# A change to a kernel

A Trainium2 kernel in Tile for eight cores. Each change is traced through the code before it is run; then its result is given, and at the end why.

## The inputs

From the reference program:

~~~python
D_MODEL = 1024
BATCH = 1
SEQ = 256
DEPTH = 2
CTX_LEN = 256
GRID_W = 64
EPS = 1e-6
GLA_HEADS = 4
GLA_DK = 128
GLA_DV = 256
GLA_LR = 16
GLA_TAU = 16.0
GLA_CHUNK = 64
ROPE_BASE = 10000.0
NA_HEADS = 8
NA_HD = 64
WIN_R = 8
WIN_C = 16
N_EXPERTS = 16
N_GROUPS = 4
EXPERTS_PER_GROUP = N_EXPERTS // N_GROUPS
TOP_K = 2
D_FF_EXPERT = 1024
MOE_BLOCK = 128
GLA_QK = GLA_HEADS * GLA_DK
GLA_V = GLA_HEADS * GLA_DV
NA_W = NA_HEADS * NA_HD
IN_SIZES = (GLA_QK, GLA_QK, GLA_V, GLA_V, 2 * GLA_LR, NA_W, NA_W, NA_W, D_MODEL, D_MODEL)
IN_COLS = sum(IN_SIZES)
kernel_name = 'hybrid_gla_natten_moe_prefix_dit'
_drawn_inputs = setup_float32
def setup_float32(seed: int = 0) -> dict:
    key = jax.random.key(0)
    ks = jax.random.split(key, 24)
    D = D_MODEL
    def nrm(k, shape, s):
        return jax.random.normal(k, shape, jnp.float32) * s
    return {
        'x': nrm(ks[0], (BATCH, SEQ, D), 1.0),
        'c': nrm(ks[1], (BATCH, D), 1.0),
        'ctx': nrm(ks[2], (BATCH, CTX_LEN, D), 1.0),
        'c_ctx': nrm(ks[3], (D,), 1.0),
        'w_ada': nrm(ks[4], (DEPTH, D, 6 * D), 0.5 * D ** -0.5),
        'b_ada': nrm(ks[5], (DEPTH, 6 * D), 0.01),
        'norm1_w': 1.0 + nrm(ks[6], (DEPTH, D), 0.05),
        'norm2_w': 1.0 + nrm(ks[7], (DEPTH, D), 0.05),
        'w_in': nrm(ks[8], (DEPTH, D, IN_COLS), D ** -0.5),
        'w_gk_up': nrm(ks[9], (DEPTH, 2, GLA_LR, GLA_QK), GLA_LR ** -0.5),
        'b_gk': nrm(ks[10], (DEPTH, 2, GLA_QK), 0.1),
        'gla_norm_w': 1.0 + nrm(ks[11], (DEPTH, GLA_DV), 0.05),
        'rpb': nrm(ks[12], (DEPTH, NA_HEADS, 2 * WIN_R - 1, 2 * WIN_C - 1), 0.1),
        'w_bo_gla': nrm(ks[13], (DEPTH, GLA_V, D), GLA_V ** -0.5),
        'w_bo_na': nrm(ks[14], (DEPTH, NA_W, D), NA_W ** -0.5),
        'w_out': nrm(ks[15], (DEPTH, D, D), D ** -0.5),
        'w_router': nrm(ks[16], (D, N_EXPERTS), D ** -0.5),
        'b_router': nrm(ks[17], (N_EXPERTS,), 0.01),
        'w1': nrm(ks[18], (DEPTH, N_EXPERTS, D, D_FF_EXPERT), D ** -0.5),
        'w3': nrm(ks[19], (DEPTH, N_EXPERTS, D, D_FF_EXPERT), D ** -0.5),
        'w2': nrm(ks[20], (DEPTH, N_EXPERTS, D_FF_EXPERT, D), D_FF_EXPERT ** -0.5),
        'final_norm_w': 1.0 + nrm(ks[21], (D,), 0.05),
    }
def setup_float32(seed=0):
    import zlib
    import numpy as np
    out = dict(_drawn_inputs(seed))
    spreads = {}
    factors = {'b_gk': 3.409, 'rpb': 17.163, 'gla_norm_w': 3.23}
    for name, (base, spread) in spreads.items():
        noise = np.random.default_rng([zlib.crc32(name.encode()), seed]).standard_normal(out[name].shape)
        drawn = base * np.exp(spread * noise) if base else spread * noise
        out[name] = __import__('jax').numpy.asarray(drawn.astype(out[name].dtype))
    for name, factor in factors.items():
        out[name] = (out[name] * factor).astype(out[name].dtype)
    return out
def setup_inputs():
    return {k: jnp.asarray(v).astype(jnp.bfloat16) for k, v in setup_float32(0).items()}
~~~

## The kernel

This version passes the check below. Parts that the changes do not touch are left out, as marked.

~~~python
import numpy as np
import ml_dtypes
import concourse.bass as bass
from concourse import mybir
from concourse.kernels.custom_comms.mesh import (
    tile_mesh_allgather_device,
    tile_mesh_alltoall_device,
)
F32 = mybir.dt.float32
BF = mybir.dt.bfloat16
U32 = mybir.dt.uint32
I32 = mybir.dt.int32
ACT = mybir.ActivationFunctionType
OP = mybir.AluOpType
AX = mybir.AxisListType
GROUPS = [list(range(8))]
EPS = 1e-6
ALL8 = ("core_a", "core_b", "hbm")
CAP = (128, 96)
LR, QO, KO, NQ, NK, GO, GA, GB, VO, NV, WC = 0, 32, 160, 288, 352, 416, 544, 672, 800, 928, 992
def input_shard_spec():
    return {
        "w1": (None, ALL8, None, None),
        "w3": (None, ALL8, None, None),
        "w2": (None, ALL8, None, None),
        "rpb": (None, ALL8, None, None),
        "w_ada": (None, None, ALL8),
        "b_ada": (None, ALL8),
    }
def _consts():
    bf = ml_dtypes.bfloat16
    i = np.arange(128)
    ident = np.eye(128)
    perm = np.zeros((128, 128))
    for d in range(128):
        base, o = d - d % 64, d % 64
        if o < 32:
            perm[base + o + 32, d] = -1.0
        else:
            perm[base + o - 32, d] = 1.0
    same = (i[:, None] // 64) == (i[None] // 64)
    le = i[:, None] <= i[None]
    ge = i[:, None] >= i[None]
    lt = i[:, None] < i[None]
    gt = i[:, None] > i[None]
    tri = np.concatenate([same & le, same & gt, same & ge, same & lt], 1) / 16.0
    gmask = np.concatenate([same & le, same & ge], 1)
    ones = np.ones((128, 128))
# ... lines 49 to 60 left out
    namask = np.where(ok, 0.0, -1e30)
    iota = np.broadcast_to(np.arange(128)[None], (128, 128))
    parts = [ident, perm, tri, gmask, ones, slt64, slt32, cos, sin, namask, iota]
    names = ["ident", "perm", "tri", "gmask", "ones", "slt64", "slt32", "cos", "sin", "namask", "iota"]
    off, o = {}, 0
    for n, p in zip(names, parts):
# ... lines 67 to 69 left out
def kernel(tc, ins, outs, dbg=None):
# ... lines 71 to 77 left out
    with ExitStack() as es:
# ... lines 79 to 81 left out
        pa = es.enter_context(tc.sbuf_pool(name="pa", bufs=1))
        pp = es.enter_context(tc.psum_pool(name="pp", bufs=4))
        pd = es.enter_context(tc.tile_pool(name="pd", bufs=1, space=bass.MemoryType.DRAM))
        bank = dict(alt=True, n=0)
        def PS(dt=F32, tag=None):
            if tag is None:
                tag = "ps"
                if bank["alt"]:
                    tag = ("ps", "pu")[bank["n"] % 2]
                    bank["n"] += 1
            return pp.tile([128, 512 if dt == F32 else 1024], dt, name=tag, tag=tag)
        last_mm = [None]
        def mm(o, l, r, start, stop, **kw):
            last_mm[0] = nc.tensor.matmul(o, l, r, start=start, stop=stop, **kw)
        def tr(o, i, ident):
            last_mm[0] = nc.tensor.transpose(o, i, ident)
        def warm(n):
            gate = last_mm[0]
            ps = PS()
            with tc.issue_after(gate.ins):
                for _ in range(n):
                    mm(ps[:], wz[:, 0:128], wz[:], True, True, skip_group_check=True)
        def tt(o, a, b, op, eng=None):
            (eng or nc.vector).tensor_tensor(o, a, b, op)
        def act(o, i, f, **kw):
            nc.scalar.activation(o, i, f, **kw)
        def after(dma, gate):
            if gate is not None:
                tc.add_manual_dep(dma.ins, gate.ins.name,
                                  mybir.DependencyInfo(mybir.DependencyClass.Sync, mybir.DependencyReason.DATA),
                                  reason="pace")
        def load(dst, src, gate=None):
            after(nc.sync.dma_start(out=dst, in_=src), gate)
        vrow = pc.tile([72, 128], BF, name="vrow")
        for o, src in (
            (56, ins["c"][0].rearrange("(j p) -> j p", p=128)),
            (64, ins["c_ctx"].rearrange("(j p) -> j p", p=128)),
# ... lines 119 to 123 left out
        ):
            nc.scalar.dma_start(out=vrow[o : o + src.shape[0], :], in_=src)
        CO = pc.tile([128, cdata.shape[1]], BF, name="CO")
        nc.sync.dma_start(out=CO[:, 0:128], in_=cdram[:, 0:128])
        def K(n):
            a, b = coff[n]
            return CO[:, a:b]
        wada = [pe_.tile([128, 8, 768], BF, name="wada", tag="W") for _ in range(2)]
        def load_wada(l, gate=None):
            src = ins["w_ada"][l].rearrange("(k p) c -> p k c", p=128)
            load(wada[l][:, 0:4], src[:, 0:4], gate)
            load(wada[l][:, 4:8], src[:, 4:8], gate)
        def load_win(l, gate=None):
            w = pe_.tile([128, 8, WC], BF, name="win", tag="W")
            src = ins["w_in"][l].rearrange("(k p) c -> p k c", p=128)
            for dst, off, n in (
                (LR, 3072, 32),
                (KO, 512 + head * 128, 128),
                (QO, head * 128, 128),
                (VO, 1024 + pid * 128, 128),
                (NV, 4128 + pid * 64, 64),
                (NQ, 3104 + pid * 64, 64),
                (NK, 3616 + pid * 64, 64),
                (GO, 2048 + pid * 128, 128),
                (GA, 4640 + pid * 128, 128),
                (GB, 5664 + pid * 128, 128),
            ):
                load(w[:, :, dst : dst + n], src[:, :, bass.ds(off, n)], gate)
            return w
        t7 = pa.tile([64, 14, 128], BF, name="t7", tag="prt")
        nc.vector.memset(t7[:], 0.0)
        for l in range(2):
            nc.gpsimd.dma_start(out=t7[:, l * 7 : l * 7 + 7, 48:79], in_=ins["rpb"][l, 0, 4:11, :].partition_broadcast(64))
        dr = pd.tile([14, 64, 128], BF, name="skew")
        nc.gpsimd.dma_start(out=dr[:].rearrange("r c j -> c r j"), in_=t7[:])
        nb = [pc.tile([128, 2, 256], BF, name="nb%d" % l) for l in range(2)]
        def load_nb(l, eng):
            base = dr[:]
            for rq in range(4):
                src = bass.AP(base.tensor, base.offset + (l * 7 + 3 - rq) * 8192 + 63, [[127, 64], [8192, 4], [1, 64]])
                p0 = (rq % 2) * 64
                eng.dma_start(out=nb[l][p0 : p0 + 64, rq // 2, :].rearrange("p (a b) -> p a b", a=4), in_=src)
        load_wada(0)
        xt = pa.tile([128, 4, 1024], BF, name="xt", tag="A")
# ... lines 168 to 171 left out
        for l in range(2):
            w = pc.tile([33, 256], BF, name="wgk%d" % l)
# ... lines 174 to 180 left out
        def load_merge(l, gate=None):
            wbg = pe_.tile([128, 8, 1024], BF, name="wbg", tag="W")
            load(wbg[:], ins["w_bo_gla"][l].rearrange("(k p) c -> p k c", p=128), gate)
            wo = pe_.tile([128, 8, 1024], BF, name="wo", tag="W")
            load(wo[:], ins["w_out"][l].rearrange("(k p) c -> p k c", p=128), gate)
            return wbg, wo
        def load_wbn(l, gate=None):
            wbn = pw.tile([128, 4, 1024], BF, name="wbn", tag="wbn")
            load(wbn[:], ins["w_bo_na"][l].rearrange("(k p) c -> p k c", p=128), gate)
            return wbn
        def load_expert(l, e, n, gate=None):
            w = pe_.tile([128, 8, 1024], BF, name="e" + n, tag="W")
            src = ins[n][l, e].rearrange("(k p) c -> p k c", p=128)
            load(w[:, 0:4], src[:, 0:4], gate)
            load(w[:, 4:8], src[:, 4:8], gate)
            return w
        exp_w = [[{}, {}], [{}, {}]]
# ... lines 198 to 200 left out
        wz = pc.tile([128, 512], BF, name="wz")
        nc.vector.memset(wz[:], 0.0)
        epsb = pc.tile([128, 1], F32, name="epsb")
        nc.vector.memset(epsb[:], EPS)
        oneb = pc.tile([128, 1], F32, name="oneb")
        nc.vector.memset(oneb[:], 1.0)
        ident = K("ident")
        id32 = pc.tile([128, 128], F32, name="id32")
        nc.gpsimd.tensor_copy(id32[:], ident)
        pv = PS(BF)
        tr(pv[:, 0:72], vrow[:], ident[0:72, 0:72])
        vec = pc.tile([128, 72], F32, name="vec")
        nc.vector.tensor_copy(vec[:], pv[:, 0:72])
        ce = pc.tile([128, 16], F32, name="ce")
        cflat = vec[:, 56:72]
        act(ce[:], cflat, ACT.Exp, scale=-1.0)
        nc.vector.tensor_scalar(ce[:], ce[:], 1.0, None, OP.add)
        nc.vector.reciprocal(ce[:], ce[:])
        sc = pc.tile([128, 8, 2], BF, name="sc")
        tt(sc[:].rearrange("p k v -> p v k"), ce[:].rearrange("p (v k) -> p v k", v=2), cflat.rearrange("p (v k) -> p v k", v=2), OP.mult)
        gates = {}
        def ada(l):
# ... lines 223 to 226 left out
            m = pa.tile([128, 12], F32, name="modm", tag="modm%d" % l)
            gates["m%d" % l] = nc.vector.tensor_tensor(m[:].rearrange("p (j v) -> p j v", v=2), ps[:, 0:12].rearrange("p (j v) -> p j v", v=2),
               vec[:, l * 6 : l * 6 + 6].unsqueeze(2).to_broadcast([128, 6, 2]), OP.add)
            g = pc.tile([128, 8, 12], F32, name="mods%d" % l)
            tile_mesh_allgather_device(tc, g[:], m[:], "R P F -> S P R F", replica_groups=GROUPS)
            M = g[:].rearrange("p r (j v) -> p (r j) v", v=2)
            A = []
            for mi, vo in ((1, 12 + l * 8), (4, 28 + l * 8)):
                a = pc.tile([128, 8, 2], F32, name="A%d_%d" % (l, mi))
                nc.vector.scalar_tensor_tensor(a[:], M[:, mi * 8 : mi * 8 + 8, :], 1.0,
                                               vec[:, vo : vo + 8].unsqueeze(2).to_broadcast([128, 8, 2]), OP.add, OP.mult)
                A.append(a)
            sh = lambda mi: M[:, mi * 8 : mi * 8 + 8, :]
            return dict(A1=A[0][:], B1=sh(0), G1=sh(2), A2=A[1][:], B2=sh(3), G2=sh(5))
        mod = [ada(0), None]
        gnr = pc.tile([2, 128], BF, name="gnr")
        nc.sync.dma_start(out=gnr[:], in_=ins["gla_norm_w"][:, bass.ds((pid % 2) * 128, 128)])
        win.append(load_win(0, gates["m0"]))
        load_nb(0, nc.gpsimd)
        load_nb(1, nc.gpsimd)
        xo = pc.tile([64, 1024], BF, name="xo")
        nc.sync.dma_start(out=xo[0:32, :], in_=ins["x"][0, bass.ds(pid * 32, 32), :])
        nc.sync.dma_start(out=xo[32:64, :], in_=ins["ctx"][0, bass.ds(pid * 32, 32), :])
        gnt = pc.tile([128, 2], F32, name="gnt")
        gnws = [gnt[:, l : l + 1] for l in range(2)]
        load_wada(1)
        wr = pc.tile([128, 8, 16], BF, name="wr")
        nc.sync.dma_start(out=wr[:], in_=ins["w_router"].rearrange("(k p) e -> p k e", p=128))
        br = pc.tile([128, 16], BF, name="br")
# ... lines 256 to 259 left out
        ss = pc.tile([128, 4], F32, name="ss")
        junk = pa.tile([128, 1024], BF, name="junk", tag="az")
        junk2 = pa.tile([128, 1024], BF, name="junk2", tag="sg")
        for i in range(4):
            if i % 2 == 0:
                act(junk[:], xt[:, i, :], ACT.Square, accum_out=ss[:, i : i + 1])
            else:
                nc.vector.scalar_tensor_tensor(junk2[:], xt[:, i, :], 1.0, xt[:, i, :], OP.mult, OP.mult, accum_out=ss[:, i : i + 1])
        rs = pc.tile([128, 4], F32, name="rs")
# ... lines 269 to 274 left out
        hx = pa.tile([128, 8, 512], BF, name="hx", tag="B")
        for t in range(2):
            for kk in range(2):
# ... lines 278 to 282 left out
                for k4 in range(4):
                    k = kk * 4 + k4
                    o, s = hx[:, k, t * 256 : t * 256 + 256], ps[:, k4 * 256 : k4 * 256 + 256]
                    a, b = mod[0]["A1"][:, k, t : t + 1], mod[0]["B1"][:, k, t : t + 1]
                    if k4 % 2 == 0 and kk != 1 - t or k4 == 0:
                        act(o, s, ACT.Identity, scale=a, bias=b)
                    else:
                        nc.vector.tensor_scalar(o, s, a, b, OP.mult, OP.add)
        def bc(ap, nt):
            T = nt // 32
            return ap[:, :, 0:T].unsqueeze(3).to_broadcast([128, 8, T, 32])
        def v4(ap):
            return ap.rearrange("p k (t j) -> p k t j", j=32)
        def colnorm(xin, nt, name):
            sq = pa.tile([128, 8, 64], BF, name="sq", tag="sq")
            for hf in range(2):
                act(sq[:, 4 * hf : 4 * hf + 4, 0:nt], xin[:, 4 * hf : 4 * hf + 4], ACT.Square)
            ps = PS()
            for k in range(8):
                mm(ps[:, 0:nt], K("ones"), sq[:, k, 0:nt], k == 0, k == 7)
            r = pa.tile([128, 64], F32, name="rstd", tag="rstd")
            act(r[:, 0:nt], ps[:, 0:nt], ACT.Ln, scale=1.0 / 1024, bias=epsb[:])
            act(r[:, 0:nt], r[:, 0:nt], ACT.Exp, scale=-0.5)
            return r[:, 0:nt].unsqueeze(1).to_broadcast([128, 8, nt])
        hxall = None
        for l in range(2):
            ctx_out = l == 0
            C = CAP[l]
            nt = 64 if ctx_out else 32
            NO = 512 if ctx_out else 256
            W = win[l]
# ... lines 314 to 316 left out
            else:
                def mov(k, n, H=hxall):
                    a = H[:, k // 4, :, k % 4, :].rearrange("p r (t j) -> p t r j", j=32)
                    return a if n == 512 else a[:, 0]
                hxn = pa.tile([128, 8, 512], BF, name="hx", tag="B")
                for k in range(8):
                    src = hxall[:, k // 4, :, k % 4, :].rearrange("p r (t j) -> p t r j", j=32)
                    for t in range(2):
                        dst = hxn[:, k, t * 256 : t * 256 + 256].rearrange("p (r j) -> p r j", j=32)
                        if k % 4 == 3:
                            nc.gpsimd.tensor_copy(dst, src[:, t])
                        else:
                            nc.vector.tensor_copy(dst, src[:, t])
                stat = lambda k, i: hxn[:, k, i * 128 : i * 128 + 128]
            def proj(o, col, m, n):
                for k in range(8):
                    oo = o if (l == 0) else (o.rearrange("p (t r j) -> p t r j", t=2, r=8) if n == 512 else o.rearrange("p (r j) -> p r j", r=8))
                    mm(oo, W[:, k, col : col + m], mov(k, n), k == 0, k == 7)
            tt(nb[l][:], nb[l][:], K("namask").unsqueeze(1).to_broadcast([128, 2, 256]), OP.add, nc.gpsimd)
            bank['alt'] = False
            ps = PS()
            proj(ps[0:32, 0:512], LR, 32, 512)
            lrT = pa.tile([33, 512], BF, name="lrT", tag="lrT")
            nc.gpsimd.memset(lrT[32:33, :], 1.0)
            gate = nc.vector.tensor_copy(lrT[0:32, :], ps[0:32, 0:512])
            if l == 1:
                merge_w.append(load_merge(1, gate))
                exp_w[1][0]["w1"] = load_expert(1, 0, "w1", gate)
            logg = pa.tile([128, 4, 2, 128], BF, name="logg", tag="logg")
            for g in range(2):
# ... lines 347 to 350 left out
                az = pa.tile([128, 512], F32, name="az", tag=("az", "sg")[g])
# ... lines 352 to 360 left out
            qk = pa.tile([128, 4, 256], BF, name="qk", tag="qk")
# ... lines 362 to 366 left out
            T = NO // 256
            act(qk[:, 0 : 2 * T : 2, :] if T == 2 else qk[:, 0:1, :], ps[:, 0:NO].rearrange("p (t c) -> p t c", t=T), ACT.Copy, scale=128.0 ** -0.5)
            Eb, Ec, En, dec = [], [], [], []
            E6 = pa.tile([128, 6, 4, 128], BF, name="E6", tag="E6")
            Q6 = pa.tile([128, 6, 512], BF, name="Q6", tag="Q6")
            for d in range(2):
                eb, ec, en = E6[:, d], E6[:, 2 + d], E6[:, 4 + d]
                dc = pa.tile([128, 4, 2], F32, name="dc", tag="dc%d" % d)
                for g in range(2):
                    ps = PS()
                    pv_ = ps[:].rearrange("p (i b t) -> p i b t", i=2, b=2)
                    for i in range(2):
                        mm(ps[:, i * 256 : i * 256 + 256], logg[:, g * 2 + i, d, :],
                           CO[:, coff["tri"][0] + d * 256 : coff["tri"][0] + d * 256 + 256], True, True)
                    sl = slice(g * 2, g * 2 + 2)
                    act(ec[:, sl, :], pv_[:, :, 1, :], ACT.Exp)
                    if ctx_out or g == 0:
                        act(eb[:, sl, :], pv_[:, :, 0, :], ACT.Exp)
                        act(en[:, sl, :], pv_[:, :, 1, :], ACT.Exp, scale=-1.0)
                    e0 = 63 if d == 0 else 0
                    act(dc[:, sl, :], pv_[:, :, 0, e0 : e0 + 65 : 64], ACT.Exp)
                Eb.append(eb); Ec.append(ec); En.append(en); dec.append(dc)
# ... lines 389 to 391 left out
            t1 = pa.tile([128, 512], BF, name="t1", tag="og")
            t2 = pa.tile([128, 512], BF, name="t2", tag="mT")
            v2 = lambda a: a.rearrange("p (a c) -> p a c", a=2)
            tt(v2(t1[:]), qk[:, 0:2, :], K("cos").unsqueeze(1).to_broadcast([128, 2, 256]), OP.mult)
            tt(v2(t2[:]), v2(ps[:]), K("sin").unsqueeze(1).to_broadcast([128, 2, 256]), OP.mult)
            tt(qkx, t1[:], t2[:], OP.add)
            q_ = lambda: qk[:, 0 : 2 * T : 2, :] if T == 2 else qk[:, 0:1, :]
            k_ = lambda: qk[:, 1:4:2, :]
            vt = pa.tile([128, 4, 192], BF, name="vt", tag="vt")
            for i in range(4):
# ... lines 402 to 404 left out
                if i % 2:
                    act(vt[:, i, :], ps[:, 0:192], ACT.Copy)
                else:
                    nc.vector.tensor_copy(vt[:, i, :], ps[:, 0:192])
            qe, q2, ke, kd = [], [], [], []
            NT = NO // 128
            for d in range(2):
                a = Q6[:, 0 + d]
                tt(a.rearrange("p (t c) -> p t c", t=2), k_(), Ec[d].rearrange("p (t i) c -> p t (i c)", t=2), OP.mult)
                ke.append(a)
                a = Q6[:, 2 + d]
                tt(a[:, 0:NO].rearrange("p (t c) -> p t c", t=T), q_(), En[d][:, 0:NT].rearrange("p (t i) c -> p t (i c)", t=T), OP.mult)
                q2.append(a)
                a = Q6[:, 4 + d]
                tt(a[:, 0:NO].rearrange("p (t c) -> p t c", t=T), q_(), Eb[d][:, 0:NT].rearrange("p (t i) c -> p t (i c)", t=T), OP.mult)
                qe.append(a)
            snd = pa.tile([128, 8, 5, nt], BF, name="snd", tag="C")
            nc.gpsimd.memset(snd[64:128, :, 4, :], 0.0)
            def tosnd(slot, p=128):
                return snd[0:p, :, slot, 0:nt].rearrange("p r (t j) -> p t r j", j=32)
            def fromps(ps, p=128):
                return ps.rearrange("p (t r j) -> p t r j", r=8, j=32)
            def copy_t(eng_act, slot, src, p=128):
                for t in range(T):
                    o = tosnd(slot, p)[:, t]
                    s = fromps(src)[:, t]
                    if eng_act:
                        act(o, s, ACT.Copy)
                    else:
                        nc.vector.tensor_copy(o, s)
            kdt = pa.tile([128, 2, 4, 128], BF, name="kdt", tag="kdt")
# ... lines 436 to 442 left out
            Sbt = pa.tile([128, 16, 128], BF, name="Sbt", tag="Sbt")
# ... lines 444 to 450 left out
            for s in range(7):
                for d in range(2):
                    c = order[d][s]
                    u = us[d][c % 2][:, (c // 2) * 128 : (c // 2) * 128 + 128]
                    Sn = pa.tile([128, 128], F32, name="S", tag="S%d%d" % (d, s % 2))
                    if s == 0:
                        act(Sn[:], u, ACT.Copy)
                    else:
                        nc.vector.scalar_tensor_tensor(Sn[:], S32[d][:], dec[d][:, c // 2, c % 2 : c % 2 + 1], u, OP.mult, OP.add)
                    S32[d] = Sn
                    nxt = order[d][s + 1]
                    if ctx_out or nxt < 4:
                        b = Sbt[:, d * 8 + nxt]
                        nc.gpsimd.tensor_copy(b, S32[d][:])
                        Sb[d][nxt] = b
            atm = []
            for d in range(2):
# ... lines 468 to 470 left out
                a = pa.tile([128, 512], BF, name="atm", tag="atm%d" % d)
# ... lines 472 to 474 left out
            nq = pa.tile([64, 512], BF, name="nq", tag="nq")
            nk = pa.tile([64, 512], BF, name="nk", tag="nk")
# ... lines 477 to 481 left out
            def gate_(slot, col):
                ps = PS()
                proj(ps[:, 0:NO], col, 128, NO)
                e = pa.tile([128, 512], F32, name="sg", tag=("sg", "az")[slot % 2])
                act(e[:, 0:NO], ps[:, 0:NO], ACT.Exp, scale=-1.0)
                act(e[:, 0:NO], e[:, 0:NO], ACT.Ln, bias=oneb[:])
                if slot == 1:
                    act(e[:, 0:NO], e[:, 0:NO], ACT.Exp, scale=-1.0)
                    for t in range(T):
                        nc.vector.scalar_tensor_tensor(tosnd(slot)[:, t], fromps(e[:, 0:NO])[:, t], gnw, fromps(ps[:, 0:NO])[:, t], OP.mult, OP.mult)
                else:
                    for t in range(T):
                        act(tosnd(slot)[:, t], fromps(e[:, 0:NO])[:, t], ACT.Exp, scale=-1.0)
            gate_(1, GO)
            probs = []
            prt = pa.tile([128, 4, 512], BF, name="prt", tag="prt")
            for i in range(NT):
                xq = i < 2
                ps = PS(tag="ps" if i < 3 else "pu")
                n0 = 0 if xq else 256
                mm(ps[:, n0:512], nq[:, i * 128 : i * 128 + 128], nk[:, n0:512], True, not xq, skip_group_check=True)
                if xq:
                    mm(ps[:, 0:256], ident, nb[l][:, i, :], False, True, skip_group_check=True)
                mx = pa.tile([128, 1], F32, name="mx", tag="mx%d" % i)
                nc.vector.reduce_max(mx[:], ps[:, n0:512], axis=AX.X, negate=True)
                pr = prt[:, i]
                sm = pa.tile([128, 1], F32, name="sm", tag="sm%d" % i)
# ... lines 509 to 514 left out
            for i in range(NT):
# ... lines 516 to 518 left out
                for d in range(2):
                    for c in (2 * i, 2 * i + 1):
                        if Sb[d][c] is not None:
                            todo.append((po[:, c * 64 : c * 64 + 64], Sb[d][c], qe[d][:, c * 64 : c * 64 + 64]))
                for n, (o, a, b) in enumerate(todo):
                    mm(o, a, b, n == 0, n == len(todo) - 1, skip_group_check=True)
            copy_t(False, 0, po[:, 0:NO])
            pT = pa.tile([128, 4, 256], BF, name="pT", tag="pT")
            ps = PS(BF)
# ... lines 528 to 536 left out
            if ctx_out:
                pT2 = pa.tile([128, 2, 256], BF, name="pT2", tag="pT2")
# ... lines 539 to 547 left out
            rcv = pa.tile([128, 8, 5, nt], BF, name="rcv", tag="D")
            tile_mesh_alltoall_device(tc, rcv[:].rearrange("p r a b -> p r (a b)"), snd[:].rearrange("p r a b -> p r (a b)"), replica_groups=GROUPS)
            if l == 0:
                wr32 = pc.tile([128, 8, 16], F32, name="wr32")
                nc.gpsimd.tensor_copy(wr32[:], wr[:])
                br32 = pc.tile([128, 16], F32, name="br32")
                nc.gpsimd.tensor_copy(br32[:], br[:])
                mod[1] = ada(1)
            if l == 0:
                xT = pc.tile([128, 8, 64], F32, name="xT")
# ... lines 558 to 565 left out
            sq = pa.tile([128, 8, 64], BF, name="sq", tag="sq")
            gate = nc.scalar.activation(sq[:, :, 0:nt], o_r, ACT.Square)
            if l == 0:
                exp_w[0][0]["w1"] = load_expert(0, 0, "w1", gate)
                exp_w[0][0]["w3"] = load_expert(0, 0, "w3", gate)
            else:
                exp_w[1][0]["w3"] = load_expert(1, 0, "w3", gate)
            ps = PS()
            for hf in range(2):
                mm(ps[:, 0 : 4 * nt].rearrange("p (h t) -> p h t", h=4), K("ones"), sq[:, hf::2, 0:nt], hf == 0, hf == 1)
            rg = pa.tile([128, 256], F32, name="rg", tag="lrT")
            act(rg[:, 0 : 4 * nt], ps[:, 0 : 4 * nt], ACT.Ln, scale=1.0 / 256, bias=epsb[:])
            act(rg[:, 0 : 4 * nt], rg[:, 0 : 4 * nt], ACT.Exp, scale=-0.5)
            gl = pa.tile([128, 8, 64], BF, name="gl", tag="gl")
            og = pa.tile([128, 8, 64], BF, name="og", tag="og")
# ... lines 581 to 583 left out
            na2 = pa.tile([128, 4, 64], BF, name="na2", tag="nq")
            nc.gpsimd.tensor_copy(na2[0:64, :, 0:nt], rcv[0:64, 0::2, 4, 0:nt])
            nc.vector.tensor_copy(na2[64:128, :, 0:nt], rcv[0:64, 1::2, 4, 0:nt])
            pg, pn = PS(), PS()
# ... lines 588 to 592 left out
            mT = pa.tile([128, 8, 64], BF, name="mT", tag="mT")
            ma = pa.tile([128, 8, 64], F32, name="ma", tag="ma")
            mb = pa.tile([128, 8, 64], F32, name="mb", tag="mb")
            tt(mb[:, :, 0:nt], pnv, rcv[:, :, 3, 0:nt], OP.mult)
            for hf in range(2):
                hs = slice(4 * hf, 4 * hf + 4)
                for m in range(4 * hf, 4 * hf + 4):
                    for s in range(8):
                        mm(pgv[:, m, :], wbg[:, s, m * 128 : m * 128 + 128], gl[:, s, 0:nt], s == 0, s == 7)
                tt(ma[:, hs, 0:nt], pgv[:, hs], rcv[:, hs, 2, 0:nt], OP.mult)
                tt(mT[:, hs, 0:nt], ma[:, hs, 0:nt], mb[:, hs, 0:nt], OP.add)
            py = PS()
            pyv = py[:, 0 : 8 * nt].rearrange("p (m t) -> p m t", m=8)
            x1 = pc.tile([128, 8, nt], F32, name="x1_%d" % l)
# ... lines 607 to 610 left out
            for hf in range(2):
                hs = slice(4 * hf, 4 * hf + 4)
                tt(v4(ma[:, hs, 0:nt]), v4(pyv[:, hs]), bc(mod[l]["G1"], nt)[:, hs], OP.mult)
                tt(x1[:, hs], ma[:, hs, 0:nt], xT[:, hs, 0:nt], OP.add)
            rb = colnorm(x1[:], nt, "n2")
            h = pa.tile([128, 8, 64], F32, name="h", tag="h")
            hv = h[:, :, 0:nt]
            for hf in range(2):
                hs = slice(4 * hf, 4 * hf + 4)
                tt(v4(mb[:, hs, 0:nt]), v4(x1[:, hs]), bc(mod[l]["A2"], nt)[:, hs], OP.mult)
            tt(hv, mb[:, :, 0:nt], rb, OP.mult)
            tt(v4(hv), v4(hv), bc(mod[l]["B2"], nt), OP.add)
            hb = pa.tile([128, 8, 64], BF, name="hb", tag="gl")
            nc.vector.tensor_copy(hb[:, :, 0:nt], hv)
# ... lines 625 to 630 left out
            Hs = pa.tile([128, 512], BF, name="Hs", tag="mT")
            nc.vector.tensor_copy(Hs[:, 0:dw], ps[:, 0:dw])
            Hall = pa.tile([128, 8, dw], BF, name="Hall", tag="A")
            tile_mesh_allgather_device(tc, Hall[:], Hs[:, 0:dw], "R P F -> S P R F", replica_groups=GROUPS)
            io16 = pa.tile([128, C, 16], BF, name="io16", tag="B")
            nc.gpsimd.tensor_copy(io16[:], K("iota")[:, 0:C].unsqueeze(2).to_broadcast([128, C, 16]))
            ps = PS()
            for ds_ in range(rep):
                for k in range(8):
                    mm(ps[ds_ * nt : ds_ * nt + nt, 0:16], h[:, k, 0:nt], wr32[:, k, :], k == 0, k == 7, skip_group_check=True)
            aff = pa.tile([128, 16], F32, name="aff", tag="aff")
            last = nc.scalar.activation(aff[:], ps[:, 0:16], ACT.Exp, scale=-1.0)
            with tc.issue_after(last.ins):
                nc.scalar.preload_act_table(ACT.Silu)
            nc.vector.tensor_scalar(aff[:], aff[:], 1.0, None, OP.add)
            nc.vector.reciprocal(aff[:], aff[:])
            sel = pa.tile([128, 16], F32, name="sel", tag="sel")
            tt(sel[:], aff[:], br32[:], OP.add)
            sv = sel[:].rearrange("p (g a b) -> p g a b", g=4, a=2)
            hi = pa.tile([128, 4, 2], F32, name="hi", tag="hi")
            lo = pa.tile([128, 4, 2], F32, name="lo", tag="lo")
            tt(hi[:], sv[:, :, :, 0], sv[:, :, :, 1], OP.max)
            tt(lo[:], sv[:, :, :, 0], sv[:, :, :, 1], OP.add)
            gs = pa.tile([128, 8], F32, name="gs", tag="gs")
            nc.vector.memset(gs[:, 4:8], -3e38)
            tt(gs[:, 0:4], hi[:, :, 0], hi[:, :, 1], OP.add)
            tt(gs[:, 0:4], gs[:, 0:4], lo[:, :, 0], OP.max)
            tt(gs[:, 0:4], gs[:, 0:4], lo[:, :, 1], OP.max)
            t8 = pa.tile([128, 8], F32, name="t8", tag="t8")
            i8 = pa.tile([128, 8], U32, name="i8", tag="i8")
            nc.vector.max(t8[:], gs[:])
            nc.vector.max_index(i8[:], t8[:], gs[:])
            fi = pa.tile([128, 2], F32, name="fi", tag="fi")
            nc.vector.tensor_copy(fi[:, 0:1], i8[:, 0:1])
            pen = pa.tile([128, 4], F32, name="pen", tag="pen")
            nc.vector.tensor_scalar(pen[:], K("iota")[:, 0:4], fi[:, 0:1], -1e30, OP.not_equal, OP.mult)
            tt(sel[:].rearrange("p (g a) -> p g a", g=4), sel[:].rearrange("p (g a) -> p g a", g=4),
               pen[:].unsqueeze(2).to_broadcast([128, 4, 4]), OP.add)
            nc.vector.max(t8[:], sel[:])
            nc.vector.max_index(i8[:], t8[:], sel[:])
            nc.vector.tensor_copy(fi[:], i8[:, 0:2])
            w0 = pa.tile([128, 16], F32, name="w0", tag="w0")
            wx = pa.tile([128, 16], F32, name="wx", tag="wx")
            nc.vector.scalar_tensor_tensor(w0[:], K("iota")[:, 0:16], fi[:, 0:1], aff[:], OP.is_equal, OP.mult)
            nc.vector.scalar_tensor_tensor(wx[:], K("iota")[:, 0:16], fi[:, 1:2], aff[:], OP.is_equal, OP.mult)
            tt(w0[:], w0[:], wx[:], OP.add)
            ws_ = pa.tile([128, 1], F32, name="ws", tag="ws")
            nc.vector.reduce_sum(ws_[:], w0[:], axis=AX.X)
            nc.vector.reciprocal(ws_[:], ws_[:])
            nc.vector.tensor_scalar(w0[:], w0[:], ws_[:], None, OP.mult)
            cm = pa.tile([128, 8, 2], F32, name="cm", tag="cm")
            tile_mesh_alltoall_device(tc, cm[:], w0[:].rearrange("p (s e) -> p s e", e=2), replica_groups=GROUPS)
            warm(22 if l == 0 else 14)
            mk = pa.tile([128, 8, 2], BF, name="mk", tag="mk")
            nc.vector.tensor_scalar(mk[:], cm[:], 0.0, None, OP.is_gt)
            ps = PS()
            pv3 = ps[:, 0:16].rearrange("p (r e) -> p r e", e=2)
            mm(pv3, K("slt%d" % nt)[0:nt, :], mk[0:nt], True, False, skip_group_check=True)
            for s in range(1, 8):
                mm(pv3[:, s:8, :], K("ones")[0:nt, :], mk[0:nt, 0 : 8 - s, :], False, s == 7, skip_group_check=True)
            for r in range(8):
                mm(ps[:, 16:18], K("ones")[0:nt, :], mk[0:nt, r, :], r == 0, r == 7, skip_group_check=True)
            pm = pa.tile([128, 16], F32, name="pm", tag="pm")
            mkf = mk[:].rearrange("p r e -> p (r e)")
            nc.vector.scalar_tensor_tensor(pm[:], ps[:, 0:16], 1.0, mkf, OP.add, OP.mult)
            pmb = pa.tile([128, 16], BF, name="pmb", tag="pmb")
            gate = nc.vector.tensor_scalar(pmb[:], pm[:], -1.0, None, OP.add)
            exp_w[l][0]["w2"] = load_expert(l, 0, "w2", gate)
            for n in ("w1", "w3", "w2"):
                exp_w[l][1][n] = load_expert(l, 1, n, gate)
            if l == 0:
                win.append(load_win(1))
                wbn_w.append(load_wbn(1))
            warm(5)
            cnt = pa.tile([1, 2], I32, name="cnt", tag="cnt")
            nc.vector.tensor_copy(cnt[:], ps[0:1, 16:18])
            nq_ = 8 // rep
            def onehot(pos, tag):
                P = pa.tile([128, C, 16], BF, name="Pm", tag=tag)
                for q in range(2):
                    cs = slice(q * (C // 2), (q + 1) * (C // 2))
                    tt(P[:, cs], io16[:, cs], pos[:].unsqueeze(1).to_broadcast([128, C // 2, 16]), OP.is_equal)
                return P
            def gather(P):
                xg = pa.tile([128, 8, 2 * C], BF, name="xg", tag="C")
                banks = [PS() for _ in range(4)]
                for q in range(nq_):
                    for r in range(8):
                        for ds_ in range(rep):
                            k = ds_ * nq_ + q
                            mm(banks[k // 2][:, (k % 2) * 2 * C : (k % 2 + 1) * 2 * C].rearrange("p (e c) -> p c e", e=2),
                               Hall[ds_ * nt : ds_ * nt + nt, r, q * 128 : q * 128 + 128],
                               P[ds_ * nt : ds_ * nt + nt, :, 2 * r : 2 * r + 2], r == 0, r == 7, skip_group_check=True)
                for b in range(4):
                    o = xg[:, 2 * b : 2 * b + 2, :].rearrange("p a b -> p (a b)")
                    if b >= 2:
                        act(o, banks[b][:, 0 : 4 * C], ACT.Copy)
                    else:
                        nc.vector.tensor_copy(o, banks[b][:, 0 : 4 * C])
                return xg
            def slotmajor(P, eng, tag):
                PW = pa.tile([64, C, 16], BF, name="PW", tag=tag)
                tt(PW[0:nt], P[0:nt], cm[0:nt].rearrange("p r e -> p (r e)").unsqueeze(1).to_broadcast([nt, C, 16]), OP.mult, eng)
                PT = pa.tile([128, 2, 8, nt], BF, name="PT", tag="Sbt")
                ps = PS(BF)
                for r in range(8):
                    for e in range(2):
                        o = (e * 8 + r) * nt
                        tr(ps[0:C, o : o + nt], PW[0:nt, :, 2 * r + e], ident[0:nt, 0:nt])
                nc.vector.tensor_copy(PT[0:C].rearrange("p e r t -> p (e r t)"), ps[0:C, 0 : 16 * nt])
                return PT
            def experts(xg, reload):
                gt = pa.tile([128, 2, 8, C], BF, name="gt", tag="prt")
                yt = pa.tile([128, 2, 1024], BF, name="yt", tag="E6")
                for e in range(2):
                    w1, w3, w2 = (exp_w[l][e][n] for n in ("w1", "w3", "w2"))
                    g = gt[:, e]
                    for hf in range(2):
                        p1, p3 = PS(), PS()
                        for (p, w) in ((p1, w1), (p3, w3)):
                            for f in range(4):
                                ff = (hf * 4 + f) * 128
                                for k in range(8):
                                    mm(p[:, f * C : f * C + C], w[:, k, ff : ff + 128], xg[:, k, e * C : e * C + C], k == 0, k == 7)
                        si = pa.tile([128, 512], F32, name="si", tag="az")
                        last = nc.scalar.activation(si[:, 0 : 4 * C], p1[:, 0 : 4 * C], ACT.Silu)
                        if reload and e == 1 and hf == 1:
                            with tc.issue_after(last.ins):
                                nlx()
                        tt(g[:, hf * 4 : hf * 4 + 4, :].rearrange("p a b -> p (a b)"), si[:, 0 : 4 * C], p3[:, 0 : 4 * C], OP.mult)
                    for hf in range(2):
                        p = PS()
                        for f in range(8):
                            mm(p[0:C, :], g[:, f, :], w2[:, f, hf * 512 : hf * 512 + 512], f == 0, f == 7)
                        if hf:
                            act(yt[0:C, e, 512:1024], p[0:C, :], ACT.Copy)
                        else:
                            nc.vector.tensor_copy(yt[0:C, e, 0:512], p[0:C, :])
                return yt
            def combine(yt, PT, d):
                p = PS()
                for e in range(2):
                    mm(p[:, 0 : 8 * nt], yt[0:C, e, d * 128 : d * 128 + 128], PT[0:C, e].rearrange("p r t -> p (r t)"), e == 0, e == 1)
                return p[:, 0 : 8 * nt].rearrange("p (r t) -> p r t", r=8)
            ov = [pa.tile([128, 2, 8, nt], BF, name="ov%d" % j, tag=("sg", "kdt", "qk", "logg")[j]) for j in range(4)]
            Pm = onehot(pmb, "D")
            counts = [nc.values_load(cnt[0:1, e : e + 1], min_val=0, max_val=8 * nt) for e in range(2)]
            def extra(b):
                pmx = pa.tile([128, 16], BF, name="pmx", tag="pmx")
                nc.vector.tensor_scalar(pmx[:], pm[:], -1.0 - b * C, None, OP.add)
                P = onehot(pmx, "Q6")
                yt = experts(gather(P), False)
                PT = slotmajor(P, nc.vector, "E6b")
                for d in range(8):
                    src = combine(yt, PT, d)
                    for t in range(nt // 32):
                        ts_ = slice(t * 32, t * 32 + 32)
                        o, g2 = ov[d // 2][:, d % 2, :, ts_], mod[l]["G2"][:, d, t : t + 1]
                        if b == 1:
                            nc.vector.tensor_scalar(o, src[:, :, ts_], g2, None, OP.mult)
                        else:
                            nc.vector.scalar_tensor_tensor(o, src[:, :, ts_], g2, o, OP.mult, OP.add)
            xg = gather(Pm)
            PT = slotmajor(Pm, nc.gpsimd, "Q6")
            yt = experts(xg, True)
            sd = pa.tile([128, 8, 8, nt], BF, name="sd", tag="B")
            rd = pa.tile([128, 8, 8 * nt], BF, name="rd", tag="C")
            for d in range(8):
                src = combine(yt, PT, d)
                for t in range(nt // 32):
                    o, i_, g2 = sd[:, :, d, t * 32 : t * 32 + 32], src[:, :, t * 32 : t * 32 + 32], mod[l]["G2"][:, d, t : t + 1]
                    if d % 2:
                        act(o, i_, ACT.Copy, scale=g2)
                    else:
                        nc.vector.tensor_scalar(o, i_, g2, None, OP.mult)
                if d % 4 == 3:
                    h0 = d - 3
                    tile_mesh_alltoall_device(tc, rd[:, :, h0 * nt : (h0 + 4) * nt],
                                              sd[:, :, h0 : h0 + 4, :].rearrange("p r d t -> p r (d t)"), replica_groups=GROUPS)
            warm(12)
            ps = PS()
            for hf in range(2):
                o = ps[:, hf * 4 * nt : (hf + 1) * 4 * nt]
                mm(o, id32[:], x1[:, 4 * hf : 4 * hf + 4, :], True, False, skip_group_check=True)
                for s in range(8):
                    mm(o, ident, rd[:, s, hf * 4 * nt : (hf + 1) * 4 * nt], False, s == 7, skip_group_check=True)
            x2 = ps[:, 0 : 8 * nt].rearrange("p (k t) -> p k t", k=8)
            if l == 0:
                x2s = pc.tile([128, 8, nt], F32, name="x2s")
            rb = colnorm(x2, nt, "n1")
            if l == 0:
                warm(17)
                xT = x2s
                hn = pa.tile([128, 8, 64], BF, name="hn", tag="og")
                hxall = pa.tile([128, 2, 8, 4, 64], BF, name="hxall", tag="A")
                tt(v4(mb[:, :, 0:nt]), v4(x2), bc(mod[1]["A1"], nt), OP.mult)
                for hf in range(2):
                    kk = slice(4 * hf, 4 * hf + 4)
                    tt(ma[:, kk, 0:nt], mb[:, kk, 0:nt], rb[:, kk], OP.mult)
                    tt(v4(hn[:, kk]), v4(ma[:, kk, 0:nt]), bc(mod[1]["B1"], nt)[:, kk], OP.add)
                    tile_mesh_allgather_device(tc, hxall[:, hf].rearrange("p r k t -> p r (k t)"), hn[:, kk].rearrange("p k t -> p (k t)"), "R P F -> S P R F", replica_groups=GROUPS)
                act(x2s[:], x2, ACT.Copy)
                hxall = hxall[:]
            else:
                tt(mb[:, :, 0:nt], x2, vec[:, 44:52].unsqueeze(2).to_broadcast([128, 8, nt]), OP.mult)
                fb = pa.tile([128, 8, 32], BF, name="fb", tag="nq")
                tt(fb[:], mb[:, :, 0:nt], rb, OP.mult)
                ps = PS(BF)
                for k in range(8):
                    a, b = divmod(k, 2)
                    tr(ps[a * 32 : a * 32 + 32, b * 128 : b * 128 + 128], fb[:, k, :], ident)
                fo = pa.tile([128, 256], BF, name="fo", tag="nk")
                nc.vector.tensor_copy(fo[:], ps[:, 0:256])
                fall = pa.tile([128, 8, 256], BF, name="fall", tag="A")
                tile_mesh_allgather_device(tc, fall[:], fo[:], "R P F -> S P R F", replica_groups=GROUPS)
                ov = out[0].rearrange("(r j) (a c) -> a j r c", j=32, a=4)
                for a in range(4):
                    nc.sync.dma_start(out=ov[a], in_=fall[a * 32 : a * 32 + 32, :, :])
~~~

## The check

Each version is built for the chip and then run in the instruction-level simulator with its race detector on. The run must end, and the outputs must be finite and agree with the reference within bounds. A version can fail by a data race, a semaphore race, a deadlock, NaN or inf, wrong values, a read of memory that it has not written, or a refusal by the build. The simulator fills memory that was never written with NaN and refuses most reads of bytes that still belong to an earlier tile. Tile gives a tile its slot at its first write; tiles of one tag take their slots in the order in which the code first writes them, while other ready work may be reordered; a deadlock over slots is found when the kernel is built.

## Change 1, to the kernel above

~~~diff
--- before.py
+++ after.py
@@ -13,6 +13,7 @@
 ACT = mybir.ActivationFunctionType
 OP = mybir.AluOpType
 AX = mybir.AxisListType
+ENG = mybir.ALL_ENGINES
 GROUPS = [list(range(8))]
 EPS = 1e-6
 ALL8 = ("core_a", "core_b", "hbm")
@@ -702,8 +703,13 @@
                 win.append(load_win(1))
                 wbn_w.append(load_wbn(1))
             warm(5)
-            cnt = pa.tile([1, 2], I32, name="cnt", tag="cnt")
-            nc.vector.tensor_copy(cnt[:], ps[0:1, 16:18])
+            cmax = pa.tile([1, 1], F32, name="cmax", tag="cmax")
+            nc.vector.reduce_max(cmax[:], ps[0:1, 16:18], axis=AX.X)
+            cgt = pa.tile([1, 5], F32, name="cgt", tag="cgt")
+            nc.gpsimd.tensor_scalar(cgt[:, 0:4], K("iota")[0:1, 1:5], float(C), cmax[:], OP.mult, OP.is_lt)
+            nc.gpsimd.tensor_tensor(cgt[:, 0:2], cgt[:, 0:2], cgt[:, 2:4], OP.add)
+            cnt = pa.tile([1, 1], I32, name="cnt", tag="cnt")
+            nc.gpsimd.tensor_tensor(cnt[:], cgt[:, 0:1], cgt[:, 1:2], OP.add)
             nq_ = 8 // rep
             def onehot(pos, tag):
                 P = pa.tile([128, C, 16], BF, name="Pm", tag=tag)
@@ -729,7 +735,7 @@
                         nc.vector.tensor_copy(o, banks[b][:, 0 : 4 * C])
                 return xg
             def slotmajor(P, eng, tag):
-                PW = pa.tile([64, C, 16], BF, name="PW", tag=tag)
+                PW = P if tag is None else pa.tile([64, C, 16], BF, name="PW", tag=tag)
                 tt(PW[0:nt], P[0:nt], cm[0:nt].rearrange("p r e -> p (r e)").unsqueeze(1).to_broadcast([nt, C, 16]), OP.mult, eng)
                 PT = pa.tile([128, 2, 8, nt], BF, name="PT", tag="Sbt")
                 ps = PS(BF)
@@ -774,21 +780,23 @@
                 return p[:, 0 : 8 * nt].rearrange("p (r t) -> p r t", r=8)
             ov = [pa.tile([128, 2, 8, nt], BF, name="ov%d" % j, tag=("sg", "kdt", "qk", "logg")[j]) for j in range(4)]
             Pm = onehot(pmb, "D")
-            counts = [nc.values_load(cnt[0:1, e : e + 1], min_val=0, max_val=8 * nt) for e in range(2)]
-            def extra(b):
-                pmx = pa.tile([128, 16], BF, name="pmx", tag="pmx")
-                nc.vector.tensor_scalar(pmx[:], pm[:], -1.0 - b * C, None, OP.add)
-                P = onehot(pmx, "Q6")
-                yt = experts(gather(P), False)
-                PT = slotmajor(P, nc.vector, "E6b")
-                for d in range(8):
-                    src = combine(yt, PT, d)
-                    for t in range(nt // 32):
-                        ts_ = slice(t * 32, t * 32 + 32)
-                        o, g2 = ov[d // 2][:, d % 2, :, ts_], mod[l]["G2"][:, d, t : t + 1]
-                        if b == 1:
-                            nc.vector.tensor_scalar(o, src[:, :, ts_], g2, None, OP.mult)
-                        else:
+            more = nc.values_load(cnt[0:1, 0:1], engines=ENG, min_val=0, max_val=4,
+                                  skip_runtime_bounds_check_because="a sum of four comparisons")
+            with tc.If(more > 0):
+                for o in ov:
+                    nc.vector.memset(o[:], 0.0)
+                with tc.For_i(0, more, 1):
+                    nc.vector.tensor_scalar(pm[:], pm[:], -float(C), None, OP.add)
+                    pmx = pa.tile([128, 16], BF, name="pmx", tag="pmx")
+                    nc.vector.tensor_scalar(pmx[:], pm[:], -1.0, None, OP.add)
+                    P = onehot(pmx, "Q6")
+                    yt = experts(gather(P), False)
+                    PT = slotmajor(P, nc.vector, None)
+                    for d in range(8):
+                        src = combine(yt, PT, d)
+                        for t in range(nt // 32):
+                            ts_ = slice(t * 32, t * 32 + 32)
+                            o, g2 = ov[d // 2][:, d % 2, :, ts_], mod[l]["G2"][:, d, t : t + 1]
                             nc.vector.scalar_tensor_tensor(o, src[:, :, ts_], g2, o, OP.mult, OP.add)
             xg = gather(Pm)
             PT = slotmajor(Pm, nc.gpsimd, "Q6")
@@ -804,6 +812,10 @@
                     else:
                         nc.vector.tensor_scalar(o, i_, g2, None, OP.mult)
                 if d % 4 == 3:
+                    with tc.If(more > 0):
+                        for j in (d // 2 - 1, d // 2):
+                            o = sd[:, :, 2 * j : 2 * j + 2, :]
+                            tt(o, o, ov[j][:].rearrange("p d r t -> p r d t"), OP.add)
                     h0 = d - 3
                     tile_mesh_alltoall_device(tc, rd[:, :, h0 * nt : (h0 + 4) * nt],
                                               sd[:, :, h0 : h0 + 4, :].rearrange("p r d t -> p r (d t)"), replica_groups=GROUPS)
~~~

### Trace

1. The hunks, in order.
 - `ENG = mybir.ALL_ENGINES` is a new module name.
 - `cnt` shrinks to [1,1] I32. It is made from new tiles `cmax` [1,1] and `cgt` [1,5] in `pa`, with PSUM columns 16:18 of `ps` as source.
 - `slotmajor` with tag None multiplies `P` in place instead of taking a `PW` tile.
 - `counts` and the never-called `extra` go. In their place come a `values_load` on all engines, a `tc.If(more > 0)`, memsets of the four `ov` tiles (tags sg, kdt, qk, logg), and a `tc.For_i` body that takes tags pmx, Q6, C, prt, E6, az and Sbt and the PSUM tags "ps" and "pu".
 - A second `tc.If(more > 0)` adds `ov` into `sd` before each all-to-all.

2. The count. `nc.vector.reduce_max(cmax[:], ps[0:1, 16:18], axis=AX.X)` reads PSUM on VectorE with one PSUM input and writes SBUF, which is legal. The matmuls that write `ps[:, 16:18]` run `start=r == 0, stop=r == 7` and precede it. `warm(5)` takes a "pu" tile, so `ps` need not be given up.
 Question: is the start at column 16 harmful to columns 0:16? That group is finished by then, and the clear touches bits, not data (the Trainium skill's page on PSUM). It closes.

3. The three Pool instructions. `nc.gpsimd.tensor_scalar(cgt[:, 0:4], K("iota")[0:1, 1:5], float(C), cmax[:], OP.mult, OP.is_lt)` has SBUF operands only, so the Pool ban on PSUM is kept.
 iota 1..4 is exact in bf16 and the products are fp32. For C = 128 the thresholds are 128, 256, 384, 512; for C = 96 they are 96, 192, 288, 384. The largest count is 8*64 = 512 or 8*32 = 256. A count of 128 gives 0, 129 gives 1, and 512 gives 3, because 512 < 512 is false.
 The adds fold columns 0:2 with 2:4 and then 0 with 1. Column 4 of `cgt` is never written and never read. All of it is on partition 0, so one Q7 core does the whole chain, and the accesses are declared ones that Tile orders. `cnt` receives a small whole number as I32. It closes.

4. The register. `values_load(cnt[0:1, 0:1], engines=ENG, ...)` reads a written word, after the Pool add by the tracked dependency. The range 0..4 covers 0..3. Loading on every engine fits a block whose body uses PE, ACT and DVE. Whether the names `mybir.ALL_ENGINES` and `skip_runtime_bounds_check_because` exist cannot be read from the code; no verdict rests on that.

5. How often the branch is taken. The version before never called `extra` and passes, so either no expert that matters goes over C or the lost rows stay within the bounds. 512 tokens times two choices over 16 experts is 64 on average against 128; at layer 1 it is 32 against 96. `more` is likely 0 on each core, but the branch must build and be right anyway.

6. The arithmetic if it is taken. `pm` is position+1 for a routed token and 0 otherwise. Trip 1 sets pm to pos+1-128, and `pmx` is pos-128. Tokens 128..255 match io16 0..127; an unrouted token is -129 and matches nothing. Trip 2 subtracts another 128; the last trip, the third, reaches 384..511.
 Question: does bf16 rounding in `pmx` forge a match? Values 0..127 are exact, and values above 256 round to values still above 127. It closes. `Pm` is built from `pmb`, which is written before the loop changes `pm`, so the main pass is untouched.

7. The in-place product. `tt(PW[0:nt], P[0:nt], cm...)` with `PW = P` overwrites rows 0:nt. `gather(P)` reads all rows, but it comes earlier in program order and Tile tracks the write-after-read. The transposes read `PW[0:nt, :, 2 * r + e]` afterwards. The elementwise operation maps each element to itself, and `tensor_tensor` has no two-port mode that could split the order. Both SBUF inputs start at partition 0. Nothing reads the old `P` later in the trip.

8. Tags in the loop. `xg` takes C (free after `snd` is sent; `rd` comes later), `gt` takes prt, `yt` E6, `si` az, `PT` Sbt and `P` Q6. Each holds a tile of the attention phase that is finished by then. `Hall` (A), `io16` (B) and `Pm` (D) stay live across the loop, and no loop tile uses A, B or D. `sd`, the next tile of B, is first written after the loop's last read of `io16`. The later main `P`-path tiles reuse the same tags after the loop's tiles end.
 `ov`: 2*8*64*2 = 2048 bytes. sg is 512*4 = 2048, kdt 2*4*128*2 = 2048, qk 4*256*2 = 2048 and logg 4*2*128*2 = 2048; none grows. Between the two Ifs no other tile of those four tags is written (`si` uses az). `gather` needs two "ps" and two "pu" tiles, and each of these tags has four buffers.

9. The W tag. The loop reads all six expert matrices, and the main `experts` reads them again. `load_win(1)` stands before the If in the code and is a seventh W tile.
 Question: can its slot hang on a release that lies beyond the If? The pool's buffer count is left out. With six slots the load waits for the main pass to release `w1`. An If is scheduled as one unit, but the load has no user until layer 1 and lies outside that unit, so it may be issued after it. If an If instead fixed everything before it, the build would find a deadlock. This stays an open risk, not a shown fault. The six expert loads themselves depend only on slots freed before, since the merge, `win` and `wada` tiles are finished.

10. Divergence between cores. No collective stands inside either If. A core with `more` > 0 arrives later at the all-to-all, and the others wait. Loop barriers concern the engines of one core only.

11. The second If. At d = 3, j is 0 and 1; at d = 7, j is 2 and 3. `sd[:, :, 2*j:2*j+2, :]` is [128, 8, 2, nt], and `ov[j]` rearranged "p d r t -> p r d t" is the same shape. The gate is already in `ov` through G2. The write precedes the all-to-all that reads those `sd` columns. `ov` is zeroed under the same condition, so no path reads it unwritten: `nc.vector.memset(o[:], 0.0)` closes it. The later rebinding of `ov` to the output comes after its last use.

12. Activation tables and warm-up. The loop uses Silu and Copy with `reload` False, so no early switch occurs. `last_mm` is replaced by the main pass before `warm(12)`, so no gate points into the loop.

13. Weighing. No certain fault was found. The riskiest new access is the read of `ov` in the second If, closed by the memset under the same register test. The chief remaining danger is a slot cycle over W with `load_win(1)` standing before the If, then an unknown builder name. The forecast is a pass.

Verdict before the run: it passes the check (chance of passing: 66 in 100).

### Result

The version was refused by the build.

~~~text
AssertionError: tensor_tensor on nc.gpsimd: an integer add needs in0, in1 and out of one dtype, got dt.float32, dt.float32 and dt.int32 (neuron-cc: NCC_EBIR028 "Integer TensorTensor operation add requires matching dtypes for all operands"); convert first, or use nc.vector.tensor_tensor
~~~

## Trying a fix

The message refuses an add on `nc.gpsimd` whose inputs are float32 and whose output is int32. The only add among the printed lines with those three dtypes is the new `nc.gpsimd.tensor_tensor(cnt[:], cgt[:, 0:1], cgt[:, 1:2], OP.add)`: `cgt` is F32 and `cnt` is I32. Step 3 of the trace passed it because the value is small and whole, but the rule concerns dtypes. The fold of columns 0:2 with 2:4 is F32 throughout and stands.

A repair that keeps the `tensor_tensor` add on Pool must add in one dtype and convert separately. Column 4 of `cgt` is F32 and otherwise unused, so it can hold the sum. A `nc.vector.tensor_copy` then converts it, as the replaced line did from F32 PSUM into I32 `cnt`. This keeps the additions on Pool.

~~~diff
--- before.py
+++ after.py
@@ -710,5 +710,6 @@
             nc.gpsimd.tensor_tensor(cgt[:, 0:2], cgt[:, 0:2], cgt[:, 2:4], OP.add)
             cnt = pa.tile([1, 1], I32, name="cnt", tag="cnt")
-            nc.gpsimd.tensor_tensor(cnt[:], cgt[:, 0:1], cgt[:, 1:2], OP.add)
+            nc.gpsimd.tensor_tensor(cgt[:, 4:5], cgt[:, 0:1], cgt[:, 1:2], OP.add)
+            nc.vector.tensor_copy(cnt[:], cgt[:, 4:5])
             nq_ = 8 // rep
             def onehot(pos, tag):
~~~

Both Pool adds are now float32 throughout, and the copy into `cnt` repeats a conversion the passing kernel used. The sum is 0 to 3 and exact. No tile is added or enlarged, and Tile orders the copy behind the Pool add. The build stopped before the register load, the If, the loop and the slots of tag W, so a refusal there may still show; that is the main remaining risk. Chance of passing: 73 in 100.

The patched version passed the check.

The run confirms that the float32 sum and the copy into `cnt` pass the build, and that the rest of change 1, with both Ifs and the loop, passes with it; nothing was run on a chip. The patch cures the fault, adds no order beyond the data's own, and gives up no part of the change. The run does not show that `more` was ever above 0, so the loop's arithmetic is not confirmed by it.

## Why change 1 failed

The rule that decides comes from the message: with an int32 output, the builder takes a `tensor_tensor` add on `nc.gpsimd` as an integer add and wants one dtype for all three operands. The Trainium skill's GPSIMD page says a matching thing from the other side: the native exact add applies where both inputs and the output are all one 32-bit integer dtype. Before the change no such add stood there, since `nc.vector.tensor_copy(cnt[:], ps[0:1, 16:18])` converted the counts by a copy.

On a chip. The build refuses this version, so no program exists and nothing reaches a chip.

The trace in hindsight. Step 3 went wrong where it wrote "`cnt` receives a small whole number as I32. It closes." It checked values, partitions and PSUM access, and took for granted that a Pool add converts from fp32 to int32 on output as a copy does. The dtypes of `cgt` and `cnt` were printed.

Step 3 also noted that column 4 of `cgt` "is never written and never read" and passed on. That spare column is where an fp32 sum could go.

Step 9's open worry over the W tag and `load_win(1)` did not come about: the patched version keeps that order and builds. The doubt in step 4 about builder names is answered too, since the patched version still uses both.

To carry over. When a small computation is moved to `nc.gpsimd`, compare the dtypes of in0, in1 and out of every `tensor_tensor` add: an integer add whose three dtypes differ, such as fp32 inputs into an int32 tile, is refused. Either convert the inputs to the integer dtype first, or keep the sum in fp32 and convert it by a copy, or do the add on `nc.vector`, which the message also offers.
